# A change to a kernel

A Trainium2 kernel in Tile. Each change is traced through the code before it is run; then its result is given, and at the end why.

## The inputs

From the reference program:

~~~python
D_MODEL = 1024
BATCH = 1
SEQ = 1024
DEPTH = 1
DEC_BATCH = 8
DEC_SEQ = 8
PAST_LEN = 8192
PAGE_SIZE = 128
GROUP_W = D_MODEL // 4
MIX_W = 4 * GROUP_W
RET_HEADS = 4
RET_DK = GROUP_W // RET_HEADS
RET_DV = GROUP_W // RET_HEADS
RET_CHUNK = 64
ROPE_BASE = 10000.0
HG_HEADS = 4
HG_DK = GROUP_W // HG_HEADS
HG_DV = GROUP_W // HG_HEADS
HG_CHUNK = 16
HG_MIN_FORGET = 1e-30
SSD_HEADS = 4
SSD_HEADDIM = GROUP_W // SSD_HEADS
SSD_GROUPS = 2
SSD_STATE = 128
SSD_CONV = 4
SSD_CHUNK = 128
SSD_CONV_DIM = GROUP_W + 2 * SSD_GROUPS * SSD_STATE
S5_CH = 16
S5_GROUPS = GROUP_W // S5_CH
S5_STATE = 64
D_FF = 4 * D_MODEL
IN_COLS = 8 * GROUP_W + GROUP_W + SSD_CONV_DIM + SSD_HEADS + GROUP_W
EPS = 1e-6
kernel_name = 'hybrid_retention_hgrn2_ssd_s5_step'
_first_inputs = setup_inputs
_narrow_inputs = setup_inputs
~~~

The reference program's inputs, by name, type and shape:

~~~text
x_prompt: float32 [1, 1024, 1024]
x_sample: float32 [8, 8, 1024]
state_ret: float32 [1, 8, 4, 64, 64]
state_hgrn: float32 [1, 8, 4, 64, 64]
state_ssd: float32 [1, 8, 4, 128, 64]
state_ssd_conv: float32 [1, 8, 3, 768]
state_s5_re: float32 [1, 8, 16, 64]
state_s5_im: float32 [1, 8, 16, 64]
norm_mix: float32 [1, 1024]
w_in: float32 [1, 1024, 3332]
w_out: float32 [1, 1024, 1024]
hg_lb_logits: float32 [1, 256]
ssd_conv_w: float32 [1, 4, 768]
ssd_conv_b: float32 [1, 768]
ssd_dt_bias: float32 [1, 4]
ssd_a_log: float32 [1, 4]
ssd_d: float32 [1, 4]
ssd_norm: float32 [1, 256]
s5_a_re: float32 [1, 16, 64]
s5_a_im: float32 [1, 16, 64]
s5_log_dt: float32 [1, 16]
s5_b_re: float32 [1, 16, 64, 16]
s5_b_im: float32 [1, 16, 64, 16]
s5_c_re: float32 [1, 16, 16, 64]
s5_c_im: float32 [1, 16, 16, 64]
s5_d: float32 [1, 256]
s5_glu_w: float32 [1, 256, 256]
s5_glu_b: float32 [1, 256]
norm_mlp: float32 [1, 1024]
w_up: float32 [1, 1024, 4096]
w_down: float32 [1, 4096, 1024]
norm_final: float32 [1024]
~~~

## The kernel

This version passes the check below. Parts that the changes do not touch are left out, as marked.

~~~python
import math
from contextlib import ExitStack
import numpy as np
import concourse.bass as bass
import concourse.tile as tile
from concourse import mybir
from concourse._compat import with_exitstack
F32 = mybir.dt.float32
F32R = mybir.dt.float32r
I32 = mybir.dt.int32
U8 = mybir.dt.uint8
AF = mybir.ActivationFunctionType
OP = mybir.AluOpType
AX = mybir.AxisListType
PSUM = bass.MemoryType.PSUM
DRAM = bass.MemoryType.DRAM
NT = 1088
NP = 1024
TILES = [(t * 128, 128) for t in range(8)] + [(1024, 64)]
CHUNKS = [(0, 384), (384, 384), (768, 320)]
EPS = 1e-6
COL = {'rq': 0, 'rk': 256, 'rv': 512, 'rg': 768, 'hq': 1024, 'hf': 1280, 'hi': 1536, 'hgate': 1792,
       'sz': 2048, 'sxbc': 2304, 'sdt': 3072, 'su': 3076}
IN_COLS = 3332
LOG_GAMMA = [math.log(1.0 - 2.0 ** (-5.0 - h)) for h in range(4)]
SEQ = ('qqqiiiiiii', 'BBBBiiBvvvBBvBvvBvvvBkkkkAAkkskkkxCxsBxxxsxxxxAsAAxxAssxxxxsAxxsAxxAAA', 'ooCoooooCooCCoCCooooooCooCoooCoooCooooooopppppppppCppppppppppppppppp')
ORDER = ([8, 0, 1, 2, 3, 4, 5, 6, 7], [0, 1, 2, 3, 4, 5, 6, 7, 8])
RW = 'tile'
PE_, PX_, PW_ = 2000, 0, 2000
BA, BT, BP = 2, 2, 2
NW, NSO, NSG = 9, 6, 2
RINGS = {'it': 4, 'scT': 2, 'qk': 2, 'ps': 2, 'qpk': 2, 'kh': 2, 'kst': 2, 'p0': 1, 'qh': 2, 'os': 2, 'sq': 1, 'mixt': 1,
         'ox': 1, 'S': 2, 'xbc': 2, 'qz': 2, 'z': 2, 'e': 2, 'smk': 1, 'v1': 1, 'v2': 1, 'xd': 1, 'btk': 1, 'y': 2,
         'csq': 1, 'cmix': 1, 'cox': 1, 'ST': 2}
NU, NH = 14, 8
ND1, ND2 = 17, 12
PU_ = 10
ND_ = 4
def constants():
    c = {}
    p = np.arange(128)
    ident = np.eye(128, dtype=np.float32)
    ctri = (p[:, None] <= p[None, :]).astype(np.float32)
    q = np.arange(64)
    same = (q[:, None] // 8) == (q[None, :] // 8)
    ctri_s = np.zeros((128, 64), np.float32)
    ctri_s[:64] = (same & (q[:, None] <= q[None, :])).astype(np.float32)
    bmask = np.zeros((128, 8), np.float32)
    bmask[:64] = (q[:, None] // 8) == np.arange(8)[None, :]
    frac = np.arange(32, dtype=np.float32) * np.float32(1.0 / 31.0)
    angle = np.float32(1.0) / (10000.0 ** frac.astype(np.float64)).astype(np.float32)
    rope = np.zeros((9, 128, 2, 8, 32), np.float32)
    for t, (t0, n) in enumerate(TILES):
        i = np.arange(n)
        if t < 8:
            pos, loc = t0 + i, t0 + i
        else:
            pos, loc = 8192 + i % 8, i % 8
        theta = (pos.astype(np.float32)[:, None] * angle[None, :]).astype(np.float32).astype(np.float64)
        for h in range(4):
            dq = np.exp(LOG_GAMMA[h] * (loc + 1.0))[:, None]
            dk = np.exp(-LOG_GAMMA[h] * (loc + 1.0))[:, None] * 0.125
            for s, f in ((0, np.cos(theta)), (1, np.sin(theta))):
                rope[t, :n, s, h] = f * dq
                rope[t, :n, s, 4 + h] = f * dk
    c['rope'] = rope.reshape(9, 128, 512)
    g8 = np.zeros((128, 4), np.float32)
    for pr in range(2):
        for par in range(2):
            g8[64 * par:64 * par + 64, pr] = math.exp(8 * LOG_GAMMA[2 * pr + par])
            g8[64 * par:64 * par + 64, 2 + pr] = math.exp(1024 * LOG_GAMMA[2 * pr + par])
    lev = np.zeros((128, 6, 64), np.float32)
    for i, hh in enumerate((32, 16, 8, 4, 2, 1)):
        t = np.concatenate([np.arange(b + hh, b + 2 * hh) for b in range(0, 128, 2 * hh)])
        lev[:, i] = (p[:, None] // (2 * hh) == t[None, :] // (2 * hh)) & (p[:, None] % (2 * hh) < hh)
    c['lev'] = lev
    onesb = np.zeros((128, 2), np.float32)
    onesb[:64, 0] = 1.0
    onesb[64:, 1] = 1.0
    sameb = np.zeros((128, 64), np.float32)
    sameb[:64] = same
    sgn = np.where(p < 64, -1.0, 1.0).astype(np.float32)[:, None]
    dm = np.zeros((128, 16), np.float32)
    dm[112 + np.arange(16), np.arange(16)] = 1.0
    c['ident'] = ident
    c['small'] = np.concatenate([ctri, ctri_s, bmask, g8, onesb, sameb, sgn, dm], axis=1)
    return c
@with_exitstack
def tile_hybrid_trunk(ctx: ExitStack, tc: tile.TileContext, I, O, C):
    nc = tc.nc
    V, S, G, T = nc.vector, nc.scalar, nc.gpsimd, nc.tensor
    def pool(name, bufs=1, **k):
        return ctx.enter_context(tc.tile_pool(name=name, bufs=bufs, **k))
    pers = pool('pers')
    sm_p = pool('sm', 2)
    work = {}
    dram = pool('dram', space=DRAM)
    psx = ctx.enter_context(ExitStack())
    ps = psx.enter_context(tc.tile_pool(name='ps', bufs=2, space=PSUM))
    inp = ctx.enter_context(ExitStack())
    wp = inp.enter_context(tc.tile_pool(name='wp', bufs=1))
    st = inp.enter_context(tc.tile_pool(name='st', bufs=2))
    def early(n):
        return tc.high_priority(offset=n) if n >= 0 else tc.high_priority()
    def act(out, in_, func=AF.Copy, **k):
        S.activation(out, in_, func, **k)
    def tt(out, a, b, op, eng=None):
        (eng or V).tensor_tensor(out, a, b, op=op)
    def mul(out, a, b, eng=None):
        tt(out, a, b, OP.mult, eng)
    def add(out, a, b, eng=None):
        tt(out, a, b, OP.add, eng)
    def sub(out, a, b, eng=None):
        tt(out, a, b, OP.subtract, eng)
    def stt(out, a, s, b, op0, op1):
        V.scalar_tensor_tensor(out, a, s, b, op0=op0, op1=op1)
    def ts(out, a, s1, s2=None, op0=OP.mult, op1=None, eng=None):
        if op1 is None:
            (eng or V).tensor_scalar(out, a, s1, None, op0=op0)
        else:
            (eng or V).tensor_scalar(out, a, s1, s2, op0=op0, op1=op1)
    def bc(ap, shape):
        return ap.to_broadcast(shape)
    def rsqrt(out, src, scale, eps, shape):
        p, n = shape
        a = sm_p.tile([128, 16], F32, tag='rsa', name='rsa')[:p, :n]
        y = sm_p.tile([128, 16], F32, tag='rsy', name='rsy')[:p, :n]
        w = sm_p.tile([128, 16], F32, tag='rsw', name='rsw')[:p, :n]
        ts(a, src, scale, eps, OP.mult, OP.add)
        ts(y.bitcast(I32), a.bitcast(I32), -0.5, float(0x5f1ffff9), OP.mult, OP.add)
        mul(w, y, y)
# ... lines 132 to 137 left out
    def ring(tag, shape, name=None):
        return work['p'].tile(list(shape), F32, tag=tag, name=name or tag, bufs=RINGS[tag])
    def ringc(tag, shape):
        return work['c'].tile(list(shape), F32, tag=tag, name=tag, bufs=RINGS[tag])
    def so(name, shape=(128, 512)):
        return st.tile(list(shape), F32, tag='so', name=name, bufs=NSO)
    def sg_(name, shape=(128, 512), dt=F32):
        return st.tile(list(shape), dt, tag='sg', name=name, bufs=NSG)
    ident = pers.tile([128, 128], F32, name='ident')
    nc.sync.dma_start(ident, C['ident'])
    gate = sm_p.tile([128, 1], F32, name='gate', bufs=1)
    G.memset(gate, 0.0)
    act(gate, gate, AF.Sigmoid)
    gmix = pers.tile([128, 8], F32, name='gmix')
    small = pers.tile([128, 287], F32, name='small')
# ... lines 153 to 158 left out
    lev = pers.tile([128, 6, 64], U8, name='lev')
    ss = pers.tile([128, 16], F32, name='ss')
    rstd = pers.tile([128, 16], F32, name='rstd')
    nrstd = pers.tile([128, 16], F32, name='nrstd')
    R1 = pers.tile([128, NT], F32, name='R1')
    HH = pers.tile([128, 8, NT], F32R, tag='HH', name='HH', bufs=1)
    HL = pers.tile([128, 8, NT], F32R, tag='HL', name='HL', bufs=1)
    xp = I['x_prompt'].rearrange('o t d -> (o t) d')
    xs = I['x_sample'].rearrange('b t d -> (b t) d')
    XT = {}
    def fetch_x(t):
        m = 2 if 0 < t < 7 else 1
        xt = work['p'].tile([128, 2, 1024], F32, tag='u8', name='xt', bufs=2)
        if t < 8:
            nc.sync.dma_start(xt[:, :m], xp[t * 128:(t + m) * 128].rearrange('(a p) d -> p a d', p=128))
        else:
            nc.sync.dma_start(xt[:64, 0], xs)
        for j in range(m):
            XT[t + j] = xt[:, j]
    def load_x(t):
        t0, n = TILES[t]
        xt = XT[t]
        for hf in range(2):
            pt = ps.tile([128, 4, 128], F32, tag=('tr', 'pm')[hf], name='pt', bufs=2)
            for j in range(4):
                T.transpose(pt[:, j, :n], xt[:n, hf * 512 + j * 128:hf * 512 + (j + 1) * 128], ident[:n, :n])
            hi = HH[:, 4 * hf:4 * hf + 4, t0:t0 + n]
            act(hi, pt[:, :, :n])
            sub(HL[:, 4 * hf:4 * hf + 4, t0:t0 + n], pt[:, :, :n], hi.bitcast(F32))
        s2 = sm_p.tile([128, 2], F32, tag='s2', name='s2')
        junk = sg_('xj', (128, 2, 512), mybir.dt.bfloat16)
# ... lines 190 to 194 left out
    def row_rstd():
        for a in range(0, 9, 4):
            pt = ps.tile([128, 4, 128], F32, tag='tr', name='pt', bufs=BT)
            m = min(4, 9 - a)
            for t in range(a, a + m):
                n = TILES[t][1]
                T.transpose(pt[:, t - a, :n], bc(rstd[:n, t:t + 1], [n, 128]), ident[:n, :n])
            w = sum(TILES[t][1] for t in range(a, a + m))
            act(R1[:, a * 128:a * 128 + w], pt.rearrange('p a b -> p (a b)')[:, :w])
    w_in = I['w_in'].rearrange('o k c -> (o k) c')
    def load_w(*cols):
# ... lines 206 to 208 left out
        for k in range(0, 8, per):
            raw = wp.tile([128, 520], F32, tag='raw', name='raw', bufs=3)
            hi = wp.tile([128, 520], F32R, tag='whi', name='whi', bufs=NW)
            lo = wp.tile([128, 520], F32R, tag='wlo', name='wlo', bufs=NW)
# ... lines 213 to 224 left out
    def proj_tok(w, t, n):
        t0, m = TILES[t]
        acc = ps.tile([128, 512], F32, tag='acc', name='acc', bufs=BA)
        for k in range(8):
            hi, lo = w[k]
            T.matmul(acc[:m, :n], HH[:, k, t0:t0 + m], hi[:, :n], start=k == 0, stop=False)
            T.matmul(acc[:m, :n], HH[:, k, t0:t0 + m], lo[:, :n], start=False, stop=False)
            T.matmul(acc[:m, :n], HL[:, k, t0:t0 + m], hi[:, :n], start=False, stop=k == 7)
        return acc
    def proj_feat(w, c0, ci):
        a, n = CHUNKS[ci]
        acc = ps.tile([128, 512], F32, tag='acc', name='acc', bufs=BA)
        for k in range(8):
            hi, lo = w[k]
            T.matmul(acc[:, :n], hi[:, c0:c0 + 128], HH[:, k, a:a + n], start=k == 0, stop=False)
            T.matmul(acc[:, :n], hi[:, c0:c0 + 128], HL[:, k, a:a + n], start=False, stop=False)
            T.matmul(acc[:, :n], lo[:, c0:c0 + 128], HH[:, k, a:a + n], start=False, stop=k == 7)
        return acc
    mix_d = dram.tile([8, 128, NT], F32, name='mix_d')
    x_d = dram.tile([8, 128, NT], F32, name='x_d')
    def to_mix(g, t, y, tag):
        t0, n = TILES[t]
        pt = ps.tile([128, 4, 128], F32, tag='tr', name='pt', bufs=BT)
        for j in range(2):
            T.transpose(pt[:, j, :n], y[:n, j * 128:(j + 1) * 128], ident[:n, :n])
        m = ring(tag, (128, 2, 128))
        act(m[:, :, :n], pt[:, :2, :n])
        nc.sync.dma_start(mix_d[2 * g:2 * g + 2, :, t0:t0 + n].rearrange('a p n -> p a n'), m[:, :, :n])
    def h4(ap):
        return ap.rearrange('p (h d) -> p h d', h=4)
    def per_head(ap, n):
        return bc(ap[:, :, None], [n, 4, 64])
    SCR = {}
    def scratch(key, i, shape):
        SCR[key, i] = dram.tile(list(shape), F32, name=f'{key}{i}_d')
        return SCR[key, i]
    def in_gated(key, w, t):
        t0, n = TILES[t]
        acc = proj_tok(w, t, 512)
        with early(PE_):
            v, sg = so('vg'), sg_('sg')
            act(v[:n, :256], acc[:n, :256], scale=rstd[:n, t:t + 1])
            act(sg[:n, :256], acc[:n, 256:], AF.Sigmoid, scale=rstd[:n, t:t + 1])
            stt(v[:n, 256:], acc[:n, 256:], rstd[:n, t:t + 1], sg[:n, :256], OP.mult, OP.mult)
            nc.sync.dma_start(scratch(key, t, (128, 512))[:n], v[:n])
    def in_z(w, t):
        t0, n = TILES[t]
        acc = proj_tok(w, t, 260)
        with early(PE_):
            z, sg = so('z'), sg_('sg')
            act(sg[:n, :256], acc[:n, :256], AF.Sigmoid, scale=rstd[:n, t:t + 1])
            stt(z[:n, :256], acc[:n, :256], rstd[:n, t:t + 1], sg[:n, :256], OP.mult, OP.mult)
            ts(dt[:n, 4 * t:4 * t + 4], acc[:n, 256:260], rstd[:n, t:t + 1])
            nc.sync.dma_start(scratch('z', t, (128, 256))[:n], z[:n, :256])
    def in_qk(w, t):
# ... lines 280 to 282 left out
        acc = proj_tok(w, t, 512)
        with early(PE_):
# ... lines 285 to 292 left out
            nc.sync.dma_start(scratch('qk', t, (128, 512))[:n], qk[:n])
    def in_qf(w, ci):
        a, n = CHUNKS[ci]
        d = scratch('qfk', ci, (128, 6, 384))
# ... lines 297 to 314 left out
    def row_bc(ap, n):
        return bass.AP(tensor=ap.tensor, offset=ap.offset, ap=[[0, 128], [1, n]])
    def h4(ap):
        return ap.rearrange('p (h d) -> p h d', h=4)
    def per_head(ap, n):
        return bc(ap[:, :, None], [n, 4, 64])
    def sample_pairs(po, state, qz, kt, vt, fin, out):
        px = ps.tile([128, 2, 512], F32, tag='sc', name='px', bufs=1)
        for p in range(2):
# ... lines 324 to 329 left out
            for par in range(2):
# ... lines 331 to 333 left out
                pu = ps.tile([128, 4, 128], F32, tag='tr', name='pt', bufs=BT).rearrange('p a b -> p (a b)')
# ... lines 335 to 356 left out
    def late_mix(t, y):
        t0, n = TILES[t]
        pt = ps.tile([128, 4, 128], F32, tag='tr', name='pt', bufs=BT)
        for j in range(2):
            T.transpose(pt[:, j, :n], y[:n, j * 128:(j + 1) * 128], ident[:n, :n])
        MH2, ML2 = work['late']
        act(MH2[:, :, t0:t0 + n], pt[:, :2, :n])
        sub(ML2[:, :, t0:t0 + n], pt[:, :2, :n], MH2[:, :, t0:t0 + n].bitcast(F32))
    def group_A():
        SBD = [ring('S', (128, 2, 128)) for i in range(2)]
        for s in SBD:
            G.memset(s, 0.0)
        def tile_(t):
# ... lines 370 to 374 left out
            pt = ps.tile([128, 4, 128], F32, tag='tr', name='pt', bufs=BT)
# ... lines 376 to 379 left out
            sc = ps.tile([128, 2, 512], F32, tag='sc', name='a_sc', bufs=1)
# ... lines 381 to 389 left out
            po = ps.tile([128, 512], F32, tag='pm', name='a_po', bufs=BP)
            if t < 8:
                U = po[:, 256:].rearrange('p (a b) -> p a b', a=2)
# ... lines 393 to 395 left out
            else:
                def fin(h, r, sn, s0, pu):
                    add(sn, pu, s0)
                    act(sn, sn, scale=gam[r, h // 2:h // 2 + 1])
# ... lines 400 to 429 left out
            mu = sm_p.tile([128, 4], F32, tag='mu', name='mu')
# ... lines 431 to 436 left out
            vs = sm_p.tile([128, 4], F32, tag='vs', name='vs')
            V.tensor_reduce(vs[:n], h4(sq[:n]), axis=AX.X, op=OP.add)
            yield
            rr = sm_p.tile([128, 4], F32, tag='rr', name='rr')
# ... lines 441 to 446 left out
    def group_B():
        SBD = [ring('S', (128, 2, 128)) for i in range(2)]
        SCT = [ring('scT', (128, 4, 128)) for i in range(2)]
        SCS = work['p'].tile([64, 4, 64], F32, name='b_scs', bufs=1)
        KH = [ring('kh', (128, 2, 128)) for _ in range(2)]
        QZ = [ring('qz', (128, 512)) for _ in range(2)]
# ... lines 453 to 457 left out
        def tile_(t):
# ... lines 459 to 469 left out
            def halves(ap, hh):
                v = ap.rearrange('p b (m two h) -> p b m two h', two=2, h=hh)
                return v[:, :, :, 0, :], v[:, :, :, 1, :]
# ... lines 473 to 482 left out
            for hh in levels:
# ... lines 484 to 504 left out
                if slot % 4 == 0:
                    sc = ps.tile([128, 2, 512], F32, tag='sc', name='b_scp', bufs=1)
# ... lines 507 to 527 left out
            pt = ps.tile([128, 4, 128], F32, tag='tr', name='pt', bufs=BT)
# ... lines 529 to 533 left out
            d0 = sm_p.tile([128, 4], F32, tag='d0', name='d0')
            act(d0[:n], pt[:n, 2, :4])
            yield
            po = ps.tile([128, 512], F32, tag='pm', name='b_po', bufs=BP)
            if t < 8:
                U = po[:, 256:].rearrange('p (a b) -> p a b', a=2)
# ... lines 540 to 542 left out
            else:
                def fin(h, r, sn, s0, pu):
                    tot = pre.rearrange('p a (b t) -> p a b t', t=8)[r, h // 2, :, 7:8]
                    mul(sn, s0, bc(tot, [64, 8, 64]), eng=G)
                    add(sn, sn, pu)
# ... lines 548 to 574 left out
            vs = sm_p.tile([128, 4], F32, tag='vs', name='vs')
            V.tensor_reduce(vs[:n], h4(sq[:n]), axis=AX.X, op=OP.add)
            yield
            rr = sm_p.tile([128, 4], F32, tag='rr', name='rr')
# ... lines 579 to 584 left out
    def in_xbc():
        cw = st.tile([128, 6, 4], F32, name='c_cw', bufs=1)
        for j in range(4):
            nc.sync.dma_start(cw[:, :, j], I['ssd_conv_w'][0, j].rearrange('(b p) -> p b', p=128))
        cb = st.tile([128, 6], F32, name='c_cb', bufs=1)
        nc.sync.dma_start(cb, I['ssd_conv_b'][0].rearrange('(b p) -> p b', p=128))
        halo = st.tile([128, 6, 24], F32, name='c_halo', bufs=1)
        cs = I['state_ssd_conv'][0].rearrange('b j c -> (b j) c')
        for q in range(2):
            cst = so('c_cst', (32, 384))
            nc.sync.dma_start(cst[:24], cs[:, 384 * q:384 * q + 384])
            pt = ps.tile([128, 4, 128], F32, tag='tr', name='pt', bufs=BT)
# ... lines 597 to 599 left out
        last = st.tile([128, 6, 27], F32, name='c_last', bufs=1)
        prev = st.tile([128, 6, 3], F32, name='c_prev', bufs=1)
        G.memset(prev, 0.0)
        for ci in range(3):
            scratch('xbc', ci, (128, 6, 384))
        wx = {0: load_w((COL['sxbc'], 512))}
        for m, ci in [(m, ci) for m in range(4) for ci in range(3)] + [(m, ci) for ci in range(3) for m in (4, 5)]:
# ... lines 607 to 635 left out
        for q in range(2):
            lt = so('c_lt', (32, 384))
            pt = ps.tile([128, 4, 128], F32, tag='tr', name='pt', bufs=BT)
# ... lines 639 to 644 left out
    def group_C():
        dtb, alog, dsk = (work['c'].tile([128, 4], F32, name='c_' + x, bufs=1) for x in ('dtb', 'alog', 'dsk'))
# ... lines 647 to 649 left out
        nw = work['c'].tile([128, 256], F32, name='c_nw', bufs=1)
        nc.sync.dma_start(nw, row_bc(I['ssd_norm'], 256))
        ones = work['c'].tile([128, 128], F32, name='c_ones', bufs=1)
        G.memset(ones, 1.0)
        nexp = work['c'].tile([128, 4], F32, name='c_nexp', bufs=1)
        act(nexp, alog, AF.Exp)
        ts(nexp, nexp, -1.0)
        def sm(name, n=36):
            return work['c'].tile([128, n], F32, name='c_' + name, bufs=1)
        def v9(ap):
            return ap.rearrange('p (t h) -> p t h', h=4)
# ... lines 661 to 663 left out
        act(u, ax, AF.Exp, scale=-1.0)
# ... lines 665 to 678 left out
        pb = ps.tile([128, 4, 128], F32, tag='tr', name='pt', bufs=BT).rearrange('p a b -> p (a b)')
# ... lines 680 to 695 left out
        pt = ps.tile([128, 4, 128], F32, tag='tr', name='pt', bufs=BT)
# ... lines 697 to 699 left out
        bs_d = dram.tile([36, 128], F32, name='bs_d')
        nc.sync.dma_start(bs_d, bsr[:36])
        ST = [ringc('ST', (128, 256)) for i in range(2)]
        yield
        def tile_(t):
# ... lines 705 to 712 left out
            sc = ps.tile([128, 512], F32, tag='tr', name='c_sc', bufs=2)[:, None]
# ... lines 714 to 724 left out
            pt = ps.tile([128, 4, 128], F32, tag='tr', name='pt', bufs=BT)
# ... lines 726 to 735 left out
            po = ps.tile([128, 512], F32, tag='pm', name='c_po', bufs=BP)
# ... lines 737 to 739 left out
            if t == 8:
                def cs(shape):
                    return work['stage'].tile(list(shape), F32, tag='cs', name='cs', bufs=4)
                px = ps.tile([128, 512], F32, tag='tr', name='px', bufs=2)[:, None]
                for p in range(2):
# ... lines 745 to 753 left out
                    for par in range(2):
# ... lines 755 to 757 left out
                        pu = ps.tile([128, 4, 128], F32, tag='tr', name='pt', bufs=BT).rearrange('p a b -> p (a b)')
# ... lines 759 to 781 left out
            if t < 8:
                U = ps.tile([128, 512], F32, tag='pm', name='c_U', bufs=BP)[:, :256].rearrange('p (a b) -> p a b', a=2)
# ... lines 784 to 798 left out
            vs = sm_p.tile([128, 4], F32, tag='vs', name='vs')
            V.tensor_reduce(vs[:n, :2], sq[:n].rearrange('p (g d) -> p g d', g=2), axis=AX.X, op=OP.add)
            yield
            rr = sm_p.tile([128, 4], F32, tag='rr', name='rr')
# ... lines 803 to 809 left out
    low = pers.tile([128, 2], F32, name='b_low')
    oml = pers.tile([128, 2], F32, name='b_oml')
    def group_D(wu):
        def d2(name, shape=(128, 4, 132)):
            m = int(np.prod(shape[1:]))
            tag, nb = ('d2', ND2) if m > 256 else ('d1', ND1)
            return work['p'].tile(list(shape), F32, tag=tag, name=name, bufs=nb)
        cell = work['p'].tile([128, 64, 16], F32, name='d_cell', bufs=1)
        used = [0]
        def nt(m=1):
            a = cell[:, used[0]:used[0] + m, :]
            used[0] += m
            return a[:, 0] if m == 1 else a.rearrange('p a b -> p (a b)')
# ... lines 823 to 829 left out
        pt = ps.tile([128, 4, 128], F32, tag='tr', name='pt', bufs=BT)
# ... lines 831 to 834 left out
        act(lim, pt[:, 1, :16])
        def rnd(out, x, scale):
            ts(out, x, scale, 12582912.0, OP.mult, OP.add)
            ts(out, out, 12582912.0, op0=OP.subtract)
        wide = [nt(3) for _ in range(4)]
        def exp_(out, x, c):
            n, r, p_, w = (a[:, :c] for a in wide)
            ts(x, x, -87.0, 88.0, OP.max, OP.min)
            rnd(n, x, 1.4426950408889634)
            stt(r, n, -0.693359375, x, OP.mult, OP.add)
            stt(r, n, 2.12194440e-4, r, OP.mult, OP.add)
            ts(p_, r, 1.0 / 5040)
            for c in (1.0 / 720, 1.0 / 120, 1.0 / 24, 1.0 / 6, 0.5, 1.0):
                stt(p_, p_, c, r, OP.add, OP.mult)
            ts(w.bitcast(I32), n, 127.0, op0=OP.add)
            ts(w.bitcast(I32), w.bitcast(I32), 23, op0=OP.logical_shift_left)
            stt(out, p_, 1.0, w, OP.add, OP.mult)
        def sincos(so, co, y):
            n, r, r2, a, b, j, q, w, z = (nt() for _ in range(9))
            rnd(n, y, 2.0 / math.pi)
            stt(r, n, -1.5703125, y, OP.mult, OP.add)
# ... lines 856 to 886 left out
            mul(co, co, b)
        lg, xx, ex = (nt(3)[:, :34] for _ in range(3))
        lg = lg[:, 32:]
        nc.sync.dma_start(lg, I['hg_lb_logits'].rearrange('o (b p) -> p (o b)', p=128))
        sub(xx[:, 32:], lg, lg)
        step, y1, s1, c1 = nt(), nt(), nt(), nt()
        exp_(step, ldt, 16)
        mul(xx[:, :16], lre, step)
# ... lines 895 to 903 left out
        pw = work['p'].tile([128, 2, 8, 16], F32, name='d_pw', bufs=1)
        wa = work['p'].tile([128, 4, 16], F32, name='d_wa', bufs=1)
# ... lines 906 to 917 left out
        E = []
        uc, us = c1, s1
        w1, w2, w3 = nt(), nt(), nt()
        for i in range(9):
            nc_, ns_ = nt(), nt()
            mul(w1, uc, uc)
            mul(w2, us, us)
# ... lines 925 to 933 left out
        nr, den = wide[0][:, :16], wide[1][:, :16]
        qr, qi = nt(), nt()
        ts(nr, pw[:, 0, 0], -1.0, op0=OP.add)
        mul(den, lre, lre)
# ... lines 938 to 948 left out
        b1, b2 = d2('d_b1', (128, 16, 16)), d2('d_b2', (128, 16, 16))
        for i, nm in enumerate(('s5_b_re', 's5_b_im')):
            src = I[nm][0].rearrange('g p c -> p g c')
            nc.sync.dma_start(b1[64 * i:64 * i + 64], src)
# ... lines 953 to 955 left out
        def gb(ap):
            return bc(ap[:, :, None], [128, 16, 16])
        mul(BB1, b1, gb(qr), eng=G)
        mul(bw, b2, gb(qi), eng=G)
        add(BB1, BB1, bw, eng=G)
        mul(BB2, b2, gb(qr), eng=G)
        mul(bw, b1, gb(qi), eng=G)
        sub(BB2, BB2, bw, eng=G)
        ct = []
        for i in range(2):
            cn = d2('d_cn', (128, 2, 128))
            for c, nm in enumerate(('s5_c_re', 's5_c_im')):
                o = 64 * (c if i == 0 else 1 - c)
                nc.sync.dma_start(cn[:, :, o:o + 64], I[nm][0].rearrange('(a g) c p -> (g c) a p', a=2))
            pt = ps.tile([128, 4, 128], F32, tag='tr', name='pt', bufs=BT)
            for a in range(2):
                T.transpose(pt[:, a, :], cn[:, a, :], ident)
            x = d2('d_ct', (128, 16, 16))
            act(x.rearrange('p (a g) c -> p a (g c)', a=2), pt[:, :2, :])
# ... lines 975 to 981 left out
        for i in range(2):
            sn = d2('d_sn', (128, 128))
            for c, nm in enumerate(('state_s5_re', 'state_s5_im')):
                o = 64 * (c if i == 0 else 1 - c)
                nc.sync.dma_start(sn[:, o:o + 64], I[nm][0].rearrange('b g p -> (b g) p'))
            pt = ps.tile([128, 4, 128], F32, tag='tr', name='pt', bufs=BT)
            T.transpose(pt[:, 0, :], sn, ident)
            x = d2('d_s0', (128, 8, 16))
            act(x.rearrange('p b g -> p (b g)'), pt[:, 0, :])
            s0.append(x)
        ts(s0[1], s0[1], sgn)
        rd = dram.tile([NP], F32, name='rstd_d')
        nc.sync.dma_start(rd.rearrange('(t p) -> p t', p=128), rstd[:, :8])
        rD = nt(1)
        nc.sync.dma_start(rD[:, :8], rd.rearrange('(n t) -> n t', t=8))
        u8 = work['p'].tile([128, 16, 8, 16], F32, tag='u8', name='d_u', bufs=2)
        for t in range(8):
            acc = ps.tile([128, 512], F32, tag='acc', name='acc', bufs=BA)
            for k in range(8):
                hi, lo = wu[k]
                T.matmul(acc[:, :256], HH[:, k, t:NP:8], hi[:, :256], start=k == 0, stop=False)
                T.matmul(acc[:, :256], HH[:, k, t:NP:8], lo[:, :256], start=False, stop=False)
                T.matmul(acc[:, :256], HL[:, k, t:NP:8], hi[:, :256], start=False, stop=k == 7)
            act(u8[:, :, t], acc[:, :256].rearrange('p (g c) -> p g c', c=16), scale=rD[:, t:t + 1])
        acc = proj_tok(wu, 8, 256)
        usr = d2('d_usr', (64, 256))
        act(usr, acc[:64, :256], scale=rstd[:64, 8:9])
        usb = work['p'].tile([8, 16, 8, 16], F32, tag='u8', name='d_usb', bufs=2)
        for t in range(8):
            nc.sync.dma_start(usb[:, :, t], usr[t:64:8].rearrange('b (g c) -> b g c', c=16))
        ptu = ps.tile([128, 4, 128], F32, tag='tr', name='pt', bufs=BT)
        for g in range(16):
            T.transpose(ptu[:, 0, g * 8:g * 8 + 8], usb[:, g].rearrange('p t c -> p (t c)'), ident[:8, :8])
        uTs = d2('d_uTs', (128, 16, 8))
        act(uTs.rearrange('p a b -> p (a b)'), ptu[:, 0, :])
# ... lines 1017 to 1019 left out
        UT = []
        for q in range(4):
            pu = ps.tile([128, 4, 128], F32, tag='tr', name='pt', bufs=BT)
            for g in range(4):
                T.transpose(pu[:, g, :], u8[:, 4 * q + g].rearrange('p t c -> p (t c)'), ident)
            uT = d2('d_uT')
            act(uT[:, :, :128], pu)
            UT.append(uT)
        yg = work['p'].tile([128, 8, 16, 16], F32, tag='u8', name='d_yg', bufs=2)
        ygs = work['p'].tile([8, 8, 16, 16], F32, tag='u8', name='d_ygs', bufs=2)
# ... lines 1030 to 1037 left out
        def double(c, s, w, m, e):
            ecb, esb = (bc(x[:, :, None], [128, 16, m]) for x in e)
            lo, hi = slice(0, m), slice(m, 2 * m)
            mul(c[:, :, hi], c[:, :, lo], ecb)
            mul(w[:, :, lo], s[:, :, lo], esb)
            sub(c[:, :, hi], c[:, :, hi], w[:, :, lo])
            mul(s[:, :, hi], s[:, :, lo], ecb)
            mul(w[:, :, lo], c[:, :, lo], esb)
            add(s[:, :, hi], s[:, :, hi], w[:, :, lo])
# ... lines 1047 to 1050 left out
        pwr = work['p'].tile([128, 2, 8, 16], F32, name='d_pwr', bufs=1)
# ... lines 1052 to 1055 left out
        def outer(out, a, b, eng=None):
            mul(out, bc(a[:, :, None, :], [128, 4, 8, 16]), bc(b.rearrange('p t g -> p g t')[:, :, :, None], [128, 4, 8, 16]),
                eng=eng)
        def gelu(src, n, dst):
            y2, sg = d2('d_y2', (128, 512)), d2('d_sg', (128, 512))
            act(y2[:n], src[:n], AF.Square)
            ts(y2[:n], y2[:n], 0.044715, 1.0, OP.mult, OP.add)
            mul(y2[:n], y2[:n], src[:n])
            act(sg[:n], y2[:n], AF.Sigmoid, scale=2.0 * math.sqrt(2.0 / math.pi))
            mul(dst, src[:n].rearrange('p (g t c) -> p g t c', g=4, t=8), sg[:n].rearrange('p (g t c) -> p g t c', g=4, t=8))
        ygr = work['p'].tile([128, 512], F32, name='d_ygr', bufs=1)
        G.memset(ygr, 0.0)
        for q in range(4):
# ... lines 1069 to 1073 left out
            pf = ps.tile([128, 4, 128], F32, tag='tr', name='pt', bufs=BT)
            pk = ps.tile([128, 512], F32, tag='pm', name='d_pk', bufs=BP)
            for g in range(4):
                fg = ft[:, g].rearrange('p t c -> p (t c)')
                T.transpose(pf[:, g, :], fg, ident)
                T.matmul(pk[:, g * 16:g * 16 + 16], fg, C1[:, 4 * q + g], start=g == 0, stop=True, skip_group_check=True)
            fb = work['p'].tile([128, 4, 192], F32, tag='d3', name='d_fb', bufs=2)
            act(fb[:, :, :128], pf)
            act(fb[:, :, 128:], pf[:, :, :64])
            kb = d2('d_kb', (128, 4, 16))
            add(kb, pk[:, :64].rearrange('p (a b) -> p a b', a=4), dsk[:, gs])
            MM = d2('d_M', (128, 8, 4, 16))
            G.memset(MM, 0.0)
            for t in range(8):
                nc.sync.dma_start(MM[:16 * (t + 1), t], kb[16 * (7 - t):, :, :])
            cs, sn, tw = d2('d_cos'), d2('d_sin'), d2('d_tw')
            G.memset(cs[:, :, 0:1], 1.0)
# ... lines 1091 to 1101 left out
            pw_ = ps.tile([128, 2, 512], F32, tag='sc', name='d_pw_', bufs=1)
            for g in range(4):
                T.matmul(pw_[:, 0, g * 128:g * 128 + 128], fb[:, g, :128], UT[q][:, g, :128], start=g == 0, stop=True,
                         skip_group_check=True)
                T.matmul(pw_[:, 1, g * 128:g * 128 + 128], fb[:, g, 64:192], UT[q][:, g, :128], start=g == 0, stop=True,
                         skip_group_check=True)
            wv = pw_.rearrange('p i (g n) -> p i g n', g=4)
# ... lines 1109 to 1125 left out
            py = ps.tile([128, 512], F32, tag='pm', name='d_py', bufs=BP)
            pys = ps.tile([128, 512], F32, tag='pm', name='d_pys', bufs=BP)
            for g in range(4):
                c = slice(128 * g, 128 * g + 128)
                gg = 4 * q + g
                ga, gb_ = (x[:, g].rearrange('p t c -> p (t c)') for x in (g1, g2))
                T.matmul(py[:, c], UT[q][:, g, :128], MM[:, :, g, :], start=g == 0, stop=False, skip_group_check=True)
                T.matmul(py[:, c], cs[:, g, :128], ga, start=False, stop=False, skip_group_check=True)
                T.matmul(py[:, c], sn[:, g, :128], gb_, start=False, stop=True, skip_group_check=True)
                T.matmul(pys[:8, c], uTs[:, gg, :], MM[:, :, g, :], start=g == 0, stop=False, skip_group_check=True)
                T.matmul(pys[:8, c], s0[0][:, :, gg], ga, start=False, stop=True, skip_group_check=True)
            pws = ps.tile([128, 4, 128], F32, tag='tr', name='pt', bufs=BT)
            for g in range(4):
                T.matmul(pws[:, 0, g * 8:g * 8 + 8], fb[:, g, :128], uTs[:, 4 * q + g, :], start=g == 0, stop=True,
                         skip_group_check=True)
            act(sw[:, gs].rearrange('p a b -> p (a b)'), pws[:, 0, :32])
            act(ygr[32 * q:32 * q + 8], pys[:8])
            gelu(py, 128, yg[:, :, gs].rearrange('p t g c -> p g t c'))
        yr = d2('d_yr', (128, 512))
# ... lines 1145 to 1148 left out
        pt = ps.tile([128, 4, 128], F32, tag='tr', name='pt', bufs=BT)
        T.transpose(pt[:16, 0, :], zl[:, 0], ident)
        T.transpose(pt[:16, 1, :], zl[:, 1], ident)
        zf = d2('d_zf', (16, 2, 128))
        act(zf, pt[:16, :2, :])
# ... lines 1154 to 1163 left out
        pt = ps.tile([128, 4, 128], F32, tag='tr', name='pt', bufs=BT)
        T.transpose(pt[:, 0, :], sx.rearrange('p b g -> p (b g)'), ident)
        sf = d2('d_sf', (128, 128))
        act(sf, pt[:, 0, :])
# ... lines 1168 to 1170 left out
        for k in range(2):
            nc.sync.dma_start(gw_[k], I['s5_glu_w'][0, k * 128:k * 128 + 128])
        gbi = nt(1)
        nc.sync.dma_start(gbi[:, :2], I['s5_glu_b'].rearrange('o (b p) -> p (o b)', p=128))
        YT = {(k, nh): d2('d_yT', (128, 8, 64)) for k in range(2) for nh in range(2)}
# ... lines 1176 to 1178 left out
        for t in range(0, 8, 2):
            pt = ps.tile([128, 4, 128], F32, tag='tr', name='pt', bufs=BT)
            for i in range(2):
                for k in range(2):
                    T.transpose(pt[:, 2 * k + i, :], ygv[:, t + i, k * 128:k * 128 + 128], ident)
            for k in range(2):
                for nh in range(2):
                    act(YT[k, nh][:, t:t + 2, :], pt[:, 2 * k:2 * k + 2, 64 * nh:64 * nh + 64])
        pt = ps.tile([128, 4, 128], F32, tag='tr', name='pt', bufs=BT)
        for t in range(8):
            for k in range(2):
                T.transpose(pt[:, k, t * 8:t * 8 + 8], ygsv[:, t, k * 128:k * 128 + 128], ident[:8, :8])
        act(yTs, pt[:, :2, :64])
        for nh in range(3):
            n = 512 if nh < 2 else 64
            for o in range(2):
                pg = ps.tile([128, 512], F32, tag='pm', name='d_pg', bufs=BP)
# ... lines 1196 to 1206 left out
    dt = pers.tile([128, 36], F32, name='c_dt')
    G.memset(dt, 0.0)
    def spill_x():
        for k in range(8):
            for a, n in CHUNKS:
                x = so('xf')
                add(x[:, :n], HH[:, k, a:a + n].bitcast(F32), HL[:, k, a:a + n].bitcast(F32), eng=G)
                nc.sync.dma_start(x_d[k, :, a:a + n], x[:, :n])
            yield
    def each(f, n, *cols):
        w = load_w(*cols)
        for i in (range(n) if n < 9 else ORDER[0]):
            f(w, i)
            yield
# ... lines 1221 to 1225 left out
    def run(seq):
        for k in seq:
            next(gens[k], None)
    with tc.tile_pool(name='wD', bufs=2, side='right', reuse_waits=RW) as p:
# ... lines 1230 to 1236 left out
        nc.sync.dma_start(small, C['small'])
        wu = load_w((COL['su'], 256))
        load_x(0)
        for t in range(9):
# ... lines 1241 to 1243 left out
        row_rstd()
        group_D(wu)
        run(SEQ[0])
    mixers = ctx.enter_context(ExitStack())
    work['p'] = mixers.enter_context(tc.tile_pool(name='wC', bufs=2, side='right', reuse_waits=RW))
    work['c'] = work['p']
    with tc.tile_pool(name='wA', bufs=2, side='right', reuse_waits=RW) as p:
# ... lines 1251 to 1254 left out
    def load_mix(k, p, hi, lo):
        mf = p.tile([128, NT], F32, tag='mf', name='mf', bufs=2)
        nc.sync.dma_start(mf, mix_d[k])
        for a, n in CHUNKS:
            act(hi[:, a:a + n], mf[:, a:a + n])
            sub(lo[:, a:a + n], mf[:, a:a + n], hi[:, a:a + n].bitcast(F32))
    def load_out(d, ks, p, bufs=2):
        n = len(ks)
        raw = p.tile([128, n, 128], F32, tag='oraw', name='oraw')
# ... lines 1264 to 1271 left out
        whi = p.tile([128, n, 128], F32R, tag='ohi', name='ohi', bufs=bufs)
        wlo = p.tile([128, n, 128], F32R, tag='olo', name='olo', bufs=bufs)
# ... lines 1274 to 1276 left out
    def out_mm(acc, w, parts):
        for i, (hi, lo) in enumerate(parts):
            T.matmul(acc, w[0][:, i], hi, start=i == 0, stop=False)
            T.matmul(acc, w[0][:, i], lo, start=False, stop=False)
            T.matmul(acc, w[1][:, i], hi, start=False, stop=i == len(parts) - 1)
    LATE, EARLY = (4, 5), (6, 7, 2, 3, 0, 1)
    HF = pers.tile([128, 8, NT], F32, tag='HH', name='HF', bufs=1)
    late = mixers.enter_context(tc.tile_pool(name='late', bufs=2, side='right', reuse_waits=RW))
    work['stage'] = late
    work['late'] = HL[:, 6:8], late.tile([128, 2, NT], F32R, name='ML2', bufs=1)
    def out_early():
        with tc.tile_pool(name='o1', bufs=2, reuse_waits=RW) as o1:
            ML = o1.tile([128, 6, NT], F32R, name='ML', bufs=1)
            for i, k in enumerate(EARLY):
                load_mix(k, o1, HL[:, i], ML[:, i])
                yield
            for d in range(8):
                w = load_out(d, EARLY, o1)
                xk = o1.tile([128, NT], F32, tag='mf', name='xk', bufs=2)
                nc.sync.dma_start(xk, x_d[d])
                for a, n in CHUNKS:
                    acc = ps.tile([128, 512], F32, tag='acc', name='acc', bufs=BA)[:, :n]
# ... lines 1299 to 1302 left out
    ssq = sqp.tile([128, NT], F32, name='ssq')
    def out_late():
# ... lines 1305 to 1307 left out
        def rest(d, a, n, acc):
            x1 = HF[:, d, a:a + n]
            add(x1, x1, acc)
            act(XH[:, d, a:a + n], x1)
            sub(XL[:, d, a:a + n], x1, XH[:, d, a:a + n].bitcast(F32), eng=G if d % 3 == 1 else V)
        last = None
        for u in range(24):
            (a, n), d = CHUNKS[u // 8], u % 8
            acc = ps.tile([128, 512], F32, tag=('acc', 'pm')[u % 2], name='acc', bufs=BA)[:, :n]
# ... lines 1317 to 1328 left out
    XH = xh.tile([128, 8, NT], F32R, tag='XH', name='XH', bufs=1)
    XL = HL
    up = pool('up', reuse_waits=RW)
    gmlp = up.tile([128, 8], F32, name='gmlp')
    nc.sync.dma_start(gmlp, I['norm_mlp'].rearrange('o (k p) -> p (o k)', p=128))
    w_up, w_down = I['w_up'][0], I['w_down'][0]
    def load_up(i):
        out = []
        for k in range(0, 8, 2):
            raw = up.tile([128, 2, 256], F32, tag='uraw', name='uraw', bufs=2)
            nc.sync.dma_start(raw, w_up[k * 128:(k + 2) * 128, i * 256:i * 256 + 256].rearrange('(a p) c -> p a c', p=128))
            for j in range(2):
                hi = up.tile([128, 256], F32R, tag='uhi', name='uhi', bufs=NU)
                lo = up.tile([128, 256], F32R, tag='ulo', name='ulo', bufs=NU)
# ... lines 1343 to 1353 left out
    def accum(n):
        return ps2.tile([128, 512], F32, tag='acc', name='acc', bufs=6)[:, :n]
    mp = pool('mp', 2, reuse_waits=RW)
    ones2 = mp.tile([128, 128], F32, name='ones2', bufs=1)
    G.memset(ones2, 1.0)
    ACC = HF
    Q = R1
    qe = mp.tile([128, 9], F32, name='qe', bufs=1)
    def means():
        for a, n in CHUNKS:
            for d in range(8):
                if d == 0:
                    act(ssq[:, a:a + n], ACC[:, d, a:a + n], AF.Square)
                else:
                    sq = mp.tile([128, 384], F32, tag='sq', name='sq')[:, :n]
# ... lines 1369 to 1377 left out
    def col_sums(out, tiles=range(9)):
        tiles = list(tiles)
        pr = ps2.tile([128, 4, 128], F32, tag='tr', name='pt')[:, 0]
# ... lines 1381 to 1391 left out
    def load_down(fb, d, to=None):
        raw = mp.tile([128, 4, 128], F32, tag='draw', name='draw')
        nc.sync.dma_start(raw, w_down[fb * 512:fb * 512 + 512, d * 128:d * 128 + 128].rearrange('(f p) c -> p f c', p=128))
        if to is None:
            hi = mp.tile([128, 4, 128], F32R, tag='dhi', name='dhi')
            lo = mp.tile([128, 4, 128], F32R, tag='dlo', name='dlo')
        else:
            hi, lo = to[:, 0, d], to[:, 1, d]
        act(hi, raw)
        sub(lo, raw, hi.bitcast(F32))
        return hi, lo
    def down(w, hid, d, a, n):
        acc = accum(n)
        hi, lo = w
        for f in range(4):
            T.matmul(acc, hi[:, f], hid[f][0][:, a:a + n], start=f == 0, stop=False)
            T.matmul(acc, hi[:, f], hid[f][1][:, a:a + n], start=False, stop=False)
            T.matmul(acc, lo[:, f], hid[f][0][:, a:a + n], start=False, stop=f == 3)
        return acc
    for fb in range(8):
        hid = []
        for hf in range(2):
            w = load_up(2 * fb + hf) if fb + hf else w0
            for f in range(2):
                c = slice(f * 128, f * 128 + 128)
                hh = mp.tile([128, NT], F32R, tag='hid', name='hidh', bufs=NH)
                hl = mp.tile([128, NT], F32R, tag='hid', name='hidl', bufs=NH)
                for a, n in CHUNKS:
# ... lines 1420 to 1425 left out
                    r = mp.tile([128, 384], F32, tag='r', name='r', bufs=3)[:, :n]
# ... lines 1427 to 1442 left out
        EX = xh.tile([128, 8, NT], F32, tag='XH', name='EX', bufs=1)
# ... lines 1444 to 1447 left out
        DW = pers.tile([128, 8, NT], F32R, tag='HL', name='DW', bufs=1).rearrange('p k n -> p (k n)')
        DW = DW[:, :8192].rearrange('p (i d f c) -> p i d f c', i=2, d=8, f=4)
        def rows(t, q, tag, bufs):
            t0, m = TILES[t]
            pt = ps2.tile([128, 512], F32, tag=tag, name='pt', bufs=bufs)
            for j in range(4):
                T.transpose(pt[:m, j * 128:j * 128 + 128], ACC[:, 4 * q + j, t0:t0 + m], ident)
            return pt
        for ci, (a, n) in enumerate(CHUNKS):
            tiles = range(3 * ci, 3 * ci + 3)
            pts = {}
            for d in range(8):
# ... lines 1460 to 1466 left out
                else:
                    sq = mp.tile([128, 384], F32, tag='r', name='sq', bufs=3)[:, :n]
# ... lines 1469 to 1474 left out
            rf = sm_p.tile([128, 3], F32, tag='rf', name='rf')
            pr = ps2.tile([128, 512], F32, tag='tr', name='pr', bufs=2)
# ... lines 1477 to 1500 left out
_INS = ['x_prompt', 'x_sample', 'state_ret', 'state_hgrn', 'state_ssd', 'state_ssd_conv', 'state_s5_re',
# ... lines 1502 to 1504 left out
_OUTS = [('y_prompt', (1, 1024, 1024)), ('y_sample', (8, 8, 1024)),
# ... lines 1506 to 1509 left out
def kernel(**inputs):
# ... lines 1511 to 1514 left out
    def give(into, name, a):
        a = np.ascontiguousarray(a)
        arrays[f"in_{name}_dram"] = a
        into[name] = nc.dram_tensor(f"in_{name}_dram", a.shape, mybir.dt.from_np(a.dtype), kind="ExternalInput").ap()
# ... lines 1519 to 1522 left out
    for i, (name, shape) in enumerate(_OUTS):
        outs[name] = nc.dram_tensor(f"out_{i}_dram", shape, F32, kind="ExternalOutput").ap()
# ... lines 1525 to 1529 left out
~~~

## The check

Each version is built for the chip and then run in the instruction-level simulator with its race detector on. The run must end, and the outputs must be finite and agree with the reference within bounds. A version can fail by a data race, a semaphore race, a deadlock, NaN or inf, wrong values, a read of memory that it has not written, or a refusal by the build. The simulator fills memory that was never written with NaN and refuses most reads of bytes that still belong to an earlier tile. Tile gives a tile its slot at its first write; tiles of one tag take their slots in the order in which the code first writes them, while other ready work may be reordered; a deadlock over slots is found when the kernel is built.

## Change 1, to the kernel above

~~~diff
--- before.py
+++ after.py
@@ -33,7 +33,7 @@
          'ox': 1, 'S': 2, 'xbc': 2, 'qz': 2, 'z': 2, 'e': 2, 'smk': 1, 'v1': 1, 'v2': 1, 'xd': 1, 'btk': 1, 'y': 2,
          'csq': 1, 'cmix': 1, 'cox': 1, 'ST': 2}
 NU, NH = 14, 8
-ND1, ND2 = 17, 12
+ND1, ND2 = 16, 12
 PU_ = 10
 ND_ = 4
 def constants():
@@ -990,40 +990,22 @@
             act(x.rearrange('p b g -> p (b g)'), pt[:, 0, :])
             s0.append(x)
         ts(s0[1], s0[1], sgn)
-        rd = dram.tile([NP], F32, name='rstd_d')
-        nc.sync.dma_start(rd.rearrange('(t p) -> p t', p=128), rstd[:, :8])
-        rD = nt(1)
-        nc.sync.dma_start(rD[:, :8], rd.rearrange('(n t) -> n t', t=8))
-        u8 = work['p'].tile([128, 16, 8, 16], F32, tag='u8', name='d_u', bufs=2)
-        for t in range(8):
-            acc = ps.tile([128, 512], F32, tag='acc', name='acc', bufs=BA)
-            for k in range(8):
-                hi, lo = wu[k]
-                T.matmul(acc[:, :256], HH[:, k, t:NP:8], hi[:, :256], start=k == 0, stop=False)
-                T.matmul(acc[:, :256], HH[:, k, t:NP:8], lo[:, :256], start=False, stop=False)
-                T.matmul(acc[:, :256], HL[:, k, t:NP:8], hi[:, :256], start=False, stop=k == 7)
-            act(u8[:, :, t], acc[:, :256].rearrange('p (g c) -> p g c', c=16), scale=rD[:, t:t + 1])
-        acc = proj_tok(wu, 8, 256)
-        usr = d2('d_usr', (64, 256))
-        act(usr, acc[:64, :256], scale=rstd[:64, 8:9])
-        usb = work['p'].tile([8, 16, 8, 16], F32, tag='u8', name='d_usb', bufs=2)
-        for t in range(8):
-            nc.sync.dma_start(usb[:, :, t], usr[t:64:8].rearrange('b (g c) -> b g c', c=16))
-        ptu = ps.tile([128, 4, 128], F32, tag='tr', name='pt', bufs=BT)
-        for g in range(16):
-            T.transpose(ptu[:, 0, g * 8:g * 8 + 8], usb[:, g].rearrange('p t c -> p (t c)'), ident[:8, :8])
-        uTs = d2('d_uTs', (128, 16, 8))
-        act(uTs.rearrange('p a b -> p (a b)'), ptu[:, 0, :])
+        u_d = dram.tile([16, 16, 8, 136], F32, name='u_d')
+        for m in range(2):
+            uf = work['p'].tile([128, 8, 136], F32, tag='u8', name='d_u', bufs=2)
+            for ci, (a, n) in enumerate(CHUNKS):
+                acc = proj_feat(wu, m * 128, ci)
+                mul(uf[:, :, a // 8:(a + n) // 8].rearrange('p t n -> p n t'),
+                    acc[:, :n].rearrange('p (n t) -> p n t', t=8), R1[:, a:a + n].rearrange('p (n t) -> p n t', t=8))
+            nc.sync.dma_start(u_d[8 * m:8 * m + 8].rearrange('g c t n -> (g c) t n'), uf)
         dsk = d2('d_dsk', (128, 16, 16))
         nc.sync.dma_start(dsk.rearrange('p a b -> p (a b)'), row_bc(I['s5_d'], 256))
         mul(dsk, dsk, bc(dm[:, None, :], [128, 16, 16]), eng=G)
         UT = []
         for q in range(4):
-            pu = ps.tile([128, 4, 128], F32, tag='tr', name='pt', bufs=BT)
+            uT = d2('d_uT', (128, 4, 136))
             for g in range(4):
-                T.transpose(pu[:, g, :], u8[:, 4 * q + g].rearrange('p t c -> p (t c)'), ident)
-            uT = d2('d_uT')
-            act(uT[:, :, :128], pu)
+                nc.sync.dma_start(uT[:, g], u_d[4 * q + g].rearrange('c t n -> t c n'))
             UT.append(uT)
         yg = work['p'].tile([128, 8, 16, 16], F32, tag='u8', name='d_yg', bufs=2)
         ygs = work['p'].tile([8, 8, 16, 16], F32, tag='u8', name='d_ygs', bufs=2)
@@ -1132,11 +1114,11 @@
                 T.matmul(py[:, c], UT[q][:, g, :128], MM[:, :, g, :], start=g == 0, stop=False, skip_group_check=True)
                 T.matmul(py[:, c], cs[:, g, :128], ga, start=False, stop=False, skip_group_check=True)
                 T.matmul(py[:, c], sn[:, g, :128], gb_, start=False, stop=True, skip_group_check=True)
-                T.matmul(pys[:8, c], uTs[:, gg, :], MM[:, :, g, :], start=g == 0, stop=False, skip_group_check=True)
+                T.matmul(pys[:8, c], UT[q][:, g, 128:], MM[:, :, g, :], start=g == 0, stop=False, skip_group_check=True)
                 T.matmul(pys[:8, c], s0[0][:, :, gg], ga, start=False, stop=True, skip_group_check=True)
             pws = ps.tile([128, 4, 128], F32, tag='tr', name='pt', bufs=BT)
             for g in range(4):
-                T.matmul(pws[:, 0, g * 8:g * 8 + 8], fb[:, g, :128], uTs[:, 4 * q + g, :], start=g == 0, stop=True,
+                T.matmul(pws[:, 0, g * 8:g * 8 + 8], fb[:, g, :128], UT[q][:, g, 128:], start=g == 0, stop=True,
                          skip_group_check=True)
             act(sw[:, gs].rearrange('p a b -> p (a b)'), pws[:, 0, :32])
             act(ygr[32 * q:32 * q + 8], pys[:8])
~~~

### Trace

1. The diff, hunk by hunk.
- Hunk 1: `ND1` goes from 17 to 16, the slot count of tag `d1` in `work['p']` (pool `wD`).
- Hunk 2a: removes `rd`, `rD` (one `nt(1)` cell), `u8`, `usr`, `usb`, `ptu`, `uTs` and their matmuls and transposes. Adds the DRAM tile `u_d` [16,16,8,136], two `uf` tiles [128,8,136] of tag `u8`, six `proj_feat` calls (PSUM tag `acc`), six VectorE `mul`s reading `R1`, and two stores.
- Hunk 2b: `uT` becomes [128,4,136] (tag `d2`) and is filled by 16 DMAs from `u_d[4*q+g].rearrange('c t n -> t c n')`, replacing the transposes and `act`.
- Hunk 3: `pys` and `pws` matmuls read `UT[q][:, g, 128:]` in place of `uTs`.

2. Tag `d1`: does 16 slots suffice? `d2()` picks `d1` when `m <= 256`. The removed `usr` (m = 256) and `uTs` (m = 128) were both `d1` tiles. `uTs` was read in every q trip up to q = 3, so it held a slot through the loop. One slot and two tiles go. The passing code was at `usr` plus `uTs` live when `act(uTs...)` wrote only if `usr` was unreleased, and `usr` was done by then. Every point from `uTs` to the end of the q loop now has one fewer live tile. Before that point the printed `d1` tiles are `b1`, `b2`, two `cn`, two `ct`, two `sn`, two `s0`, plus three (`BB1`, `BB2`, `bw`) from lines 953 to 955, which are left out: at most 13. After the loop, `zf`, `sf` and the tiles of lines 1145 to 1178 are partly left out, while `kb`, `dsk`, `ct` have been released. The printed lines give no count above 16.

3. Tag `u8`, `bufs=2`. The slot size is set by `xt` [128,2,1024], 8192 bytes; `uf` is 1088 × 4 = 4352 bytes and fits. The order of first writes is the `xt` tiles, `uf`(m=0), `uf`(m=1), `yg`, `ygs`. Each `uf` is released when its store to `u_d` ends, which waits on nothing later. `yg` is first written by `gelu` in q = 0, after the store of m = 0, since `UT[0]` depends on it. No cycle over slots forms.

4. The projection. `load_w((COL['su'], 256))` gives 256 columns; `proj_feat(wu, m*128, ci)` uses `hi[:, 0:128]` and `hi[:, 128:256]`. Output `acc[:, :n]` has n = 384, 384, 320, each within one bank, with `start=k == 0` on the first matmul only. The result is feature-major: partition j of trip m is feature 128m + j, group 8m + j//16, channel j%16.

5. Scale. `R1` is written by `row_rstd()`, called just before `group_D(wu)`: a = 0 writes 0:512, a = 4 writes 512:1024, a = 8 writes 1024:1088. Each column is the token's `rstd` on all partitions, which matches the old per-token scale. The `mul` has one PSUM input (`acc`) and one SBUF input (`R1`), legal on VectorE, and both start at partition 0. Its neighbours on VectorE touch other tiles or disjoint columns, and Tile draws the edges.

6. `uf` indexing. Chunk (0,384) writes n 0:48, (384,384) writes 48:96, (768,320) writes 96:136; all 8 t each time, so all 1088 elements are written before the store. Token a + 8n' + t lands at `uf[p, t, a/8 + n']`. For prompt tokens this equals the old `HH[:, k, t:NP:8]` split, with n as block. Sample token 1024 + 8b + t lands at n = 128 + b, matching `usr[t:64:8]`. The values of `uf` are as intended.

7. The store. `u_d[8m:8m+8]` is [8,16,8,136]; `(g c)` merges because g steps 16 × 1088 and c steps 1088. The view is [128,8,136], equal to `uf`'s shape. Both trips cover g 0..15, so `u_d` is fully written, and Tile orders the loads after the stores through the DRAM tile.

8. The load into `uT`. Is the copy well formed? The destination `uT[:, g]` has shape [128,136]: dim 0 is 128 partitions, each with a run of 136. The source `u_d[4q+g]` is [16,8,136], rearranged to [8,16,136] with steps 136, 1088, 1. Element counts agree: 128 × 136 = 8 × 16 × 136 = 17408. Read in flat order, t then c, partition 16t + c would receive the run for (t, c), which is the old `(t c)` order of `pu`. The shapes do not agree, however: two dims [128,136] against three dims [8,16,136]. The source cannot be merged to 128 rows, because t steps 136 and c steps 1088, and 16 × 1088 is not 136. The destination cannot be split to [8,16,136] either: the Trainium skill, "DMA: Bandwidth & Descriptors", states that an SBUF-side pattern takes its partition from dim 0 only, so a later dim stepping partitions mis-addresses. The DMAs next to it pair equal shapes: `cn[:, :, o:o+64]` with `(g c) a p` is [128,2,64] on both sides, `MM[:16*(t+1), t]` with `kb[16*(7-t):]` is [16(t+1),4,16] on both. A mismatch of shape is not a mismatch of descriptors, though. The same page says a descriptor moves one contiguous run of the last dim, picks the engine count k as a divisor of both slowest dims, and records transfers whose two sides were split differently. Here both sides have 128 runs of 136 fp32 (544 bytes), slowest dims 128 and 8, so k = 8, 16 runs per engine: engine e reads t = e and writes partitions 16e..16e+15. That pairing is the `(t c)` order. The SBUF side steps partitions in dim 0 only. The copy is expressible and lands correctly; whether the builder itself insists on equal shapes, the Trainium skill does not say.

9. Tag `d2`. `uT` has m = 544 > 256, still `d2`; the slot grows from 528 × 4 = 2112 to 2176 bytes, 768 bytes over 12 slots. One `d1` slot (1024 bytes) is freed, a net fall of 256 bytes. The number of `d2` tiles is unchanged. All four g and all 136 columns of each `uT` are written.

10. Readers. `UT[q][:, g, :128]` is as before. `UT[q][:, g, 128:]` is [128,8]: as stationary operand into `pys[:8, c]` and as moving operand into `pws[:, 0, g*8:g*8+8]`, the same shape as `uTs[:, gg]`, holding group 4q+g, sample b, partition (t c). The offset 128 × 4 bytes is aligned. The `start=g == 0` flags are untouched.

11. Removed blocks. The `tr` tiles `ptu` and `pu` go, which only lowers pressure on that tag. `gg` is still used for `s0[0]`. Dropping `rD` shifts later `nt` cells down by one, each still distinct. Tile derives waits from accesses, so none that a remaining reader needs goes with them.

12. Weighing. No fault is certain on the printed lines: values, coverage, slots and space close. The riskiest new access is the load `uT[:, g]` from `'c t n -> t c n'`, closed by equal runs of 136 in `(t c)` order; a refusal of the unequal shapes at build remains possible, and a `d1` deadlock from unseen tiles comes second. The forecast is a pass.

Verdict before the run: it passes the check (chance of passing: 66 in 100).

### Result

The version passed the check. It also gave the right result on a Trainium2 chip.

## Why change 1 passed

A near version deadlocked:

~~~text
DeadlockException: Deadlock detected!
Tile d_kb_1394 (needed by I-1395, InstTensorTensor from kernel.py::108) is waiting for a slot of tag 'd1' of pool 'wD' (bufs=15); all of that tag's slots are held by d_BB1_969, d_BB2_970, d_C1_994, d_C2_995, d_C2s_996, d_ct_984, d_dsk_1175, d_s0_1005, d_s0_1012, d_sw_1201, d_t16c_1202, d_t16s_1203, d_t8c_1205, d_t8s_1206, d_zl_1200.
Tile acc_3274 (needed by I-3275, InstMatmult from kernel.py::230) is waiting for a slot of tag 'acc' (without tag= or offset=, a tile's tag is its name) of pool 'ps' (bufs=2); all of that tag's slots are held by acc_3041, acc_3073.
[cut]
~~~

From that version to this one:

~~~diff
--- before.py
+++ after.py
@@ -34,5 +34,5 @@
          'csq': 1, 'cmix': 1, 'cox': 1, 'ST': 2}
 NU, NH = 14, 8
-ND1, ND2 = 15, 12
+ND1, ND2 = 16, 12
 PU_ = 10
 ND_ = 4
@@ -991,12 +991,12 @@
             s0.append(x)
         ts(s0[1], s0[1], sgn)
-        uf = work['p'].tile([128, 2, 8, 136], F32, tag='u8', name='d_u', bufs=2)
         u_d = dram.tile([16, 16, 8, 136], F32, name='u_d')
         for m in range(2):
+            uf = work['p'].tile([128, 8, 136], F32, tag='u8', name='d_u', bufs=2)
             for ci, (a, n) in enumerate(CHUNKS):
                 acc = proj_feat(wu, m * 128, ci)
-                mul(uf[:, m, :, a // 8:(a + n) // 8].rearrange('p t n -> p n t'),
+                mul(uf[:, :, a // 8:(a + n) // 8].rearrange('p t n -> p n t'),
                     acc[:, :n].rearrange('p (n t) -> p n t', t=8), R1[:, a:a + n].rearrange('p (n t) -> p n t', t=8))
-            nc.sync.dma_start(u_d[8 * m:8 * m + 8].rearrange('g c t n -> (g c) t n'), uf[:, m])
+            nc.sync.dma_start(u_d[8 * m:8 * m + 8].rearrange('g c t n -> (g c) t n'), uf)
         dsk = d2('d_dsk', (128, 16, 16))
         nc.sync.dma_start(dsk.rearrange('p a b -> p (a b)'), row_bc(I['s5_d'], 256))
~~~

The tightest place is the slot count of tag `d1`, kept right by `ND1, ND2 = 16, 12`. The message shows the deciding rule at work: a tile needs a free slot of its tag at its first write, and a slot stays held until that tile's last reader has run.

The near version set `ND1` to 15. Its message shows `d_kb_1394` waiting while 15 tiles hold every `d1` slot. The write is `add(kb, pk[:, :64]..., dsk[:, gs])`, the first write of `kb`, which matches the `InstTensorTensor` of the message. The holder `d_dsk_1175` is read by that same add, `C1` is read again on every later trip of `q`, and `s0[0]` is read by `pys` matmuls that follow `MM`, which is filled from `kb`. Fifteen holders plus `kb` make 16. The other lines that differ split `uf`, a tile of tag `u8`, and add or remove no `d1` tile. The wait of `acc_3274` likely follows from this one. Tile found the deadlock while building, so nothing reached a chip.

The original kernel also held `uTs`, a `d1` tile read until `q` = 3, which gives 17, its `ND1`. The change replaces `uTs` with `UT[q][:, g, 128:]`, a `d2` tile, so the need at `kb` falls to 16 and no slot is spare.

The load from `'c t n -> t c n'` pairs 128 runs of 136 elements in `(t c)` order; the chip run gave the right result.

The trace in hindsight. Step 2 decided it: removing `uTs` leaves one fewer live `d1` tile through the `q` loop, matching 17 to 16.

Step 2 miscounts the list behind "at most 13": the message names `d_C1_994`, `d_C2_995` and `d_C2s_996`, also `d1` tiles made before that point, so its list comes to 16. That count rested on left-out lines, and `bw` as a `d1` tile was a guess. Step 12 ranked `d1` second, although it had no slot to spare.

Step 8 left open whether the builder accepts [128,136] against [8,16,136]. The build settles that it does, and the chip run settles the `(t c)` order.

To carry over. When a change lowers `bufs` for a tag, check that for each slot removed it also removes a tile that was live at the tag's fullest point, here the write of `kb` inside the `q` loop. A tile released before that point, such as `usr`, frees nothing there.
